# A change to a kernel

A Trainium2 kernel in raw Bass. Each change is traced through the code before it is run; then its result is given, and at the end why.

## The inputs

From the reference program:

~~~python
D_MODEL = 1024
BATCH = 1
SEQ = 512
DEPTH = 1
DEC_BATCH = 1
DEC_SEQ = 512
PAST_LEN = 128
N_HEADS = 8
N_KV_HEADS = 2
Q_GROUP = N_HEADS // N_KV_HEADS
HEAD_DIM = 64
WINDOW = 128
ATTN_BLOCK = 128
ATTN_WIDTH = N_HEADS * HEAD_DIM
KV_WIDTH = N_KV_HEADS * HEAD_DIM
N_FOURIER_GROUPS = 8
FOURIER_GROUP_DIM = 64
FOURIER_WIDTH = N_FOURIER_GROUPS * FOURIER_GROUP_DIM
N_BRANCHES = 2
IN_WIDTH = FOURIER_WIDTH + ATTN_WIDTH + 2 * KV_WIDTH + N_BRANCHES * D_MODEL
PEER_HEADS = 8
PEER_NKEYS = 128
PEER_N_EXPERTS = PEER_NKEYS * PEER_NKEYS
PEER_TOPK = 16
PEER_KEY_DIM = 128
PEER_CHUNK = 128
PLE_DIM = 256
DEEPNORM_ALPHA = (2 * DEPTH) ** 0.25
DEEPNORM_BETA = (8 * DEPTH) ** -0.25
LN_EPS = 1e-5
NEG_INF = -1e30
kernel_name = 'hybrid_fnet_swa_peer_encoder'
_drawn_inputs = setup_inputs
def setup_inputs(seed: int = 0) -> dict:
    key = jax.random.key(seed)
    ks = jax.random.split(key, 24)
    f32 = jnp.float32
    def nrm(k, shape, scale):
        return jax.random.normal(k, shape, f32) * scale
    return {
        'x_prompt': nrm(ks[0], (BATCH, SEQ, D_MODEL), 1.0),
        'x_sample': nrm(ks[1], (DEC_BATCH, DEC_SEQ, D_MODEL), 1.0),
        'p_prompt': nrm(ks[2], (DEPTH, BATCH, SEQ, PLE_DIM), 1.0),
        'p_sample': nrm(ks[3], (DEPTH, DEC_BATCH, DEC_SEQ, PLE_DIM), 1.0),
        'emb_ln_g': 1.0 + nrm(ks[4], (D_MODEL,), 0.02),
        'emb_ln_b': nrm(ks[5], (D_MODEL,), 0.02),
        'w_in': nrm(ks[6], (DEPTH, D_MODEL, IN_WIDTH), D_MODEL ** -0.5),
        'attn_sink': nrm(ks[7], (DEPTH, N_HEADS), 1.0),
        'w_fourier_out': nrm(ks[8], (DEPTH, FOURIER_WIDTH, D_MODEL), FOURIER_WIDTH ** -0.5),
        'w_attn_out': nrm(ks[9], (DEPTH, ATTN_WIDTH, D_MODEL), ATTN_WIDTH ** -0.5),
        'w_out': nrm(ks[10], (DEPTH, D_MODEL, D_MODEL), DEEPNORM_BETA * D_MODEL ** -0.5),
        'ln1_g': 1.0 + nrm(ks[11], (DEPTH, D_MODEL), 0.02),
        'ln1_b': nrm(ks[12], (DEPTH, D_MODEL), 0.02),
        'peer_w_q': nrm(ks[13], (DEPTH, D_MODEL, PEER_HEADS * 2 * PEER_KEY_DIM), D_MODEL ** -0.5),
        'peer_keys': nrm(ks[14], (DEPTH, PEER_HEADS, 2, PEER_NKEYS, PEER_KEY_DIM), PEER_KEY_DIM ** -0.5),
        'peer_u': nrm(ks[15], (DEPTH, PEER_N_EXPERTS, D_MODEL), D_MODEL ** -0.5),
        'peer_v': nrm(ks[16], (DEPTH, PEER_N_EXPERTS, D_MODEL), DEEPNORM_BETA),
        'ple_w_gate': nrm(ks[17], (DEPTH, D_MODEL, D_MODEL), D_MODEL ** -0.5),
        'ple_w_proj': nrm(ks[18], (DEPTH, PLE_DIM, D_MODEL), DEEPNORM_BETA * PLE_DIM ** -0.5),
        'ln2_g': 1.0 + nrm(ks[19], (DEPTH, D_MODEL), 0.02),
        'ln2_b': nrm(ks[20], (DEPTH, D_MODEL), 0.02),
    }
def setup_inputs(seed=0):
    import zlib
    import numpy as np
    out = dict(_drawn_inputs(seed))
    spreads = {}
    factors = {'attn_sink': 6.114, 'ln2_g': 2.835, 'ln2_b': 2.949}
    for name, (base, spread) in spreads.items():
        noise = np.random.default_rng([zlib.crc32(name.encode()), seed]).standard_normal(out[name].shape)
        drawn = base * np.exp(spread * noise) if base else spread * noise
        out[name] = __import__('jax').numpy.asarray(drawn.astype(out[name].dtype))
    for name, factor in factors.items():
        out[name] = (out[name] * factor).astype(out[name].dtype)
    return out
~~~

## The kernel

This version passes the check below. Parts that the changes do not touch are left out, as marked.

~~~python
from contextlib import ExitStack
import concourse.bass as bass
from concourse import mybir
F32 = mybir.dt.float32
F32R = mybir.dt.float32r
U32 = mybir.dt.uint32
ALU = mybir.AluOpType
ACT = mybir.ActivationFunctionType
AX_X = mybir.AxisListType.X
P = 128
SEQS = 2
T = 512
NT = T // P
D = 1024
KD = D // P
HEADS, KV_HEADS, HEAD_DIM = 8, 2, 64
Q_GROUP = HEADS // KV_HEADS
WINDOW = 128
FOURIER = 512
FT = FOURIER // P
GROUP_DIM = 64
PEER_HEADS, NKEYS, TOPK = 8, 128, 16
SIDES = 2 * PEER_HEADS
HK = PEER_HEADS * TOPK
PLE = 256
ALPHA = 2 ** 0.25
LN_EPS = 1e-5
NEG_INF = -1e30
LOWEST = -3.0e38
FQK_TILES = FT + FT + KV_HEADS
V_TILE = FQK_TILES
MERGE_AT = V_TILE + 1
OUT_AT = MERGE_AT + 3 * KD
QUERY_AT = OUT_AT + KD
PLE_AT = QUERY_AT + SIDES
LAYER_TILES = PLE_AT + 2 * (KD // 2 + 1)
EXPERT_TILES = NKEYS
STREAM = LAYER_TILES + EXPERT_TILES
OUTS = NT * 2
CHOICE_TILES = 10
LOOP_TILES = 20
CHOICE_PAIRS = [(0, 2), (2, 4), (4, CHOICE_TILES // 2)]
UNITS = NT * KV_HEADS
BATCH = 8
BATCHES = P // BATCH
SETTLE_TILES = 4
SPREAD_AT = NT * CHOICE_TILES + SETTLE_TILES
LAST_AT = SPREAD_AT + NT * LOOP_TILES
ALONE = 9
G_PIECES = 8
assert G_PIECES <= ALONE
ORDER = []
for at in range(BATCHES):
    ORDER.append(("batch", at))
    before, after = (n * (LOOP_TILES - ALONE) // BATCHES for n in (at, at + 1))
    ORDER += [("tile", e) for e in range(before, after)]
ORDER += [("tile", e) for e in range(LOOP_TILES - ALONE, LOOP_TILES)]
assert len(ORDER) == LOOP_TILES + BATCHES
assert LAST_AT < EXPERT_TILES and (EXPERT_TILES - LAST_AT) % 2 == 0
NORMS = [(0, 0), (0, 1), (1, 0), (0, 2), (1, 1), (1, 2)]
DEEP = 4
AHEAD = 6
EARLY_AT = EXPERT_TILES // 2
assert SEQS == 2 and all(n % DEEP == 0 for n in (EARLY_AT, 2 * NT, SPREAD_AT, LOOP_TILES)) and EXPERT_TILES - LAST_AT == DEEP
def nth_norm(s, which):
    return NORMS.index((s, which))
def key_tiles(blk):
    return [b for b in (blk - 1, blk, blk + 1) if 0 <= b < NT]
def encoder(nc, x, p_t, weights, u_t, v_rows, keys_t, sink, emb_g, emb_b, ln1_g, ln1_b, ln2_g, ln2_b,
            identity, key_iota, group_dft, token_dft, attn_bias, out):
    ln_params = [(emb_g, emb_b), (ln1_g, ln1_b), (ln2_g, ln2_b)]
    with ExitStack() as ctx:
        def sb(name, shape, dt=F32, scope=ctx):
            return scope.enter_context(nc.sbuf_tensor(name, shape, dt))
        def sem(name):
            return ctx.enter_context(nc.semaphore(name))
        act_dram = nc.dram_tensor("act_dram", (SEQS, NKEYS, P, T), F32, kind="Internal").ap()
        g_dram = nc.dram_tensor("g_dram", (SEQS, NKEYS, P, T), F32, kind="Internal").ap()
        ident = sb("ident", [P, P])
        iota = sb("iota", [P, P])
        sinks = sb("sinks", [P, HEADS])
        resid = sb("resid", [P, NT, D])
        ln_gb = sb("ln_gb", [P, 2, D])
        w_raw = sb("w_raw", [P, 2, D])
        w_hi = sb("w_hi", [P, 2, D], F32R)
        w_lo = sb("w_lo", [P, 2, D], F32R)
        xt_hi = sb("xt_hi", [P, KD, T], F32R)
        xt_lo = sb("xt_lo", [P, KD, T], F32R)
        bn = sb("bn", [P, NT, 2, 6])
        mv = sb("mv", [P, NT, 2])
        var_eps = sb("var_eps", [P, NT])
        std = sb("std", [P, NT])
        rstd = sb("rstd", [P, NT])
        with ExitStack() as mix:
            fm_hi = sb("fm_hi", [P, FT, T], F32R, mix)
            fm_lo = sb("fm_lo", [P, FT, T], F32R, mix)
            o_hi = sb("o_hi", [P, FT, T], F32R, mix)
            o_lo = sb("o_lo", [P, FT, T], F32R, mix)
            with ExitStack() as four:
                pq = sb("pq", [P, NT, 2, FOURIER], F32, four)
                dft = sb("dft", [P, 2, NT, T], F32, four)
            m_hi = sb("m_hi", [P, KD, T], F32R, mix)
            m_lo = sb("m_lo", [P, KD, T], F32R, mix)
            gdft = sb("gdft", [P, 2 * P], F32, mix)
            with ExitStack() as att:
                fqk = sb("fqk", [P, 2 * FT, T], F32, att)
                k_half = sb("k_half", [P, KV_HEADS, 2, T], F32, att)
# ... lines 108 to 113 left out
                neg_max = sb("neg_max", [P, 2, Q_GROUP], F32, att)
                sink_ex = sb("sink_ex", [P, 2, Q_GROUP], F32, att)
                row_sum = sb("row_sum", [P, 2, Q_GROUP], F32, att)
                row_inv = sb("row_inv", [P, 2, Q_GROUP], F32, att)
            with ExitStack() as mrg:
                sig = sb("sig", [P, 2, 2, T], F32, mrg)
                gated = sb("gated", [P, 2, 2, T], F32, mrg)
                merged = sb("merged", [P, 2, T], F32, mrg)
        experts = ctx.enter_context(ExitStack())
        act_t = sb("act_t", [P, 2, T], F32, experts)
        u_raw = sb("u_raw", [P, DEEP, D], F32, experts)
        with ExitStack() as route:
            all_t = sb("all_t", [P, 3, T], F32, route)
            gate_hi = sb("gate_hi", [P, T], F32R, route)
            gate_lo = sb("gate_lo", [P, T], F32, route)
            with ExitStack() as choice:
                score = sb("score", [P, NT, SIDES, NKEYS], F32, choice)
                with ExitStack() as query:
                    keys = sb("keys", [P, SIDES, NKEYS], F32, query)
                    q_t = sb("q_t", [P, 2, T], F32, query)
# ... lines 134 to 137 left out
                    ple_t = sb("ple_t", [P, NT, T], F32, query)
                with ExitStack() as pick:
                    tile_sc = sb("tile_sc", [P, SIDES, NKEYS], F32, pick)
                    rest_sc = sb("rest_sc", [P, SIDES, NKEYS], F32, pick)
# ... lines 142 to 159 left out
                g_tile = sb("g_tile", [P, NKEYS, P], F32, spread)
        with ExitStack() as second:
            early = sb("early", [P, NT, D], F32, second)
# ... lines 163 to 171 left out
        ps = ctx.enter_context(nc.psum_tensor("ps", [P, 8, T], F32))
        consts_in, mix_in, keys_in, pt_in = sem("consts_in"), sem("mix_in"), sem("keys_in"), sem("pt_in")
        x_in = [sem(f"x_in{tt}") for tt in range(NT)]
# ... lines 175 to 184 left out
        v_t_copied, v_ps = sem("v_t_copied"), sem("v_ps")
        dft_in, early_moved = sem("dft_in"), sem("early_moved")
        v_copied = sem("v_copied")
        pq_ps, pq_copied, fm_ps, fm_hi_made, fm_lo_made = (
# ... lines 189 to 199 left out
            sem("pt_hi_made"), sem("pt_lo_made"), sem("sig_p_made"), sem("ple_read"), sem("ple_added"))
        tile_copied, tile_read = sem("tile_copied"), sem("tile_read")
        gate_x_made, gate_e_made, chosen_made = sem("gate_x_made"), sem("gate_e_made"), sem("chosen_made")
        chosen_ps, chosen_copied = sem("chosen_ps"), sem("chosen_copied")
        hot_made = sem("hot_made")
        hot_used = sem("hot_used")
        g_copied = sem("g_copied")
        g_stored = sem("g_stored")
        act_made = sem("act_made")
        act_stored = [sem(f"act_stored{k}") for k in range(2)]
        u_in, v_in, act_back, g_back = ([sem(f"{n}{k}") for k in range(DEEP)] for n in ("u_in", "v_in", "act_back", "g_back"))
        ga_made = sem("ga_made")
        a_hi_made, a_lo_made = sem("a_hi_made"), sem("a_lo_made")
        v_hi_made = sem("v_hi_made")
        v_lo_made = [sem(f"v_lo_made{h}") for h in range(2)]
        down_done = sem("down_done")
        out_ps, outs_added = sem("out_ps"), sem("outs_added")
        block = ctx.enter_context(nc.Block())
        def cols_of(tt):
            return slice(tt * P, (tt + 1) * P)
        def slot_free(m):
            return m + 1
        def made(m):
            return m + 3
        def landed(m, slot):
            return 8 * (m - slot) + 16
        def deep_landed(n, slot):
            return 16 // DEEP * (n - slot) + 16
        def slot_left(m, slot):
            return 8 * (m - slot) + 16
        @block.sync
        def _(sp):
            def load_w(m, slot, source):
                sp.wait_ge(w_lo_made[1], slot_free(m))
                sp.dma_start(w_raw[:, slot, :], source).then_inc(w_in[slot], 16)
            def load_layer(s, first, last):
                pairs = (last - first) // 2
                with sp.Fori(0, pairs) as i:
                    for j in range(2):
                        m = s * STREAM + first + j
                        load_w(2 * i + m, m % 2, weights[bass.ds(2 * i + first + j, 1), :, :].rearrange("a p n -> (a p) n"))
                if (last - first) % 2:
                    m = s * STREAM + last - 1
                    load_w(m, m % 2, weights[last - 1])
            def load_ln(s, which):
                use = nth_norm(s, which)
                if use:
                    sp.wait_ge(ln_done, NT * use)
                g, b = ln_params[which]
                for k, row in enumerate((g, b)):
                    sp.dma_start(ln_gb[:, k, :], row.rearrange("(a n) -> a n", a=1).to_broadcast([P, D])).then_inc(gb_in, 16)
            def load_u(s, n, slot):
                sp.wait_ge(w_lo_made[1], made(s * STREAM + LAYER_TILES + n + slot - DEEP))
                sp.dma_start(u_raw[:, slot, :], u_t[bass.ds(n + slot, 1), :, :].rearrange("a p n -> (a p) n")).then_inc(u_in[slot], 16)
            def store_act(s, n, slot):
                sp.wait_ge(act_made, 2 + s * EXPERT_TILES + n + 1)
                sp.dma_start(act_dram[s, bass.ds(n, 1), :, :].rearrange("a p n -> (a p) n"), act_t[:, slot, :]).then_inc(act_stored[slot], 16)
            def first_pass(s, n, e):
                load_u(s, n + e - e % DEEP + DEEP, e % DEEP)
                store_act(s, n + e, e % 2)
            def store_gates(s, tt, piece):
                n = NKEYS // G_PIECES
                rows = slice(piece * n, (piece + 1) * n)
                sp.dma_start(g_dram[s, rows, :, bass.ds(tt * P, P)].rearrange("i j t -> j i t"), g_tile[:, rows, :]).then_inc(g_stored, 16)
            def second_pass(s, n, slot, first=False):
                e0 = s * EXPERT_TILES
                if not first:
                    sp.wait_ge(v_lo_made[1], 2 + e0 + n + slot - DEEP + 1)
                sp.dma_start(v_raw[:, slot, :], v_rows[bass.ds((n + slot) * P, P), :]).then_inc(v_in[slot], 16)
                if not first:
                    sp.wait_ge(ga_made, 2 + e0 + n + slot - DEEP + 1)
                sp.wait_ge(act_stored[slot % 2], 16 + landed(e0 + n + slot, slot % 2))
                sp.dma_start(act_in[:, slot, :], act_dram[s, bass.ds(n + slot, 1), :, :].rearrange("a p n -> (a p) n")).then_inc(act_back[slot], 16)
                sp.dma_start(g_in[:, slot, :], g_dram[s, bass.ds(n + slot, 1), :, :].rearrange("a p n -> (a p) n")).then_inc(g_back[slot], 16)
            sp.sem_inc(g_stored, 16)
            for slot in range(2):
                sp.sem_inc(act_stored[slot], 16)
            sp.dma_start(ident[:], identity).then_inc(consts_in, 16)
            sp.dma_start(iota[:], key_iota).then_inc(consts_in, 16)
            sp.dma_start(sinks[:], sink.to_broadcast([P, HEADS])).then_inc(consts_in, 16)
            for s in range(SEQS):
                base = s * STREAM
                if s == 0:
                    for tt in range(NT):
                        sp.dma_start(resid[:, tt, :], x[s, cols_of(tt), :]).then_inc(x_in[tt], 16)
                        if tt == 0:
                            load_ln(s, 0)
                load_layer(s, AHEAD if s else 0, 8)
                if s:
                    sp.wait_ge(outs_added, s * OUTS)
                sp.dma_start(gdft[:], group_dft).then_inc(mix_in, 16)
                sp.dma_start(bias[:], attn_bias).then_inc(mix_in, 16)
                load_layer(s, 8, MERGE_AT)
                if s:
                    sp.wait_ge(early_moved, NT)
                sp.dma_start(dft[:], token_dft.rearrange("c (t p) n -> p c t n", p=P)).then_inc(dft_in, 16)
                load_ln(s, 1)
                load_layer(s, MERGE_AT, QUERY_AT + 2)
                sp.wait_ge(w_used, made(base + QUERY_AT - 1))
                sp.wait_ge(m_lo_made, 2 + KD * (s + 1))
                sp.dma_start(keys[:], keys_t).then_inc(keys_in, 16)
                sp.dma_start(pt_raw[:], p_t[s]).then_inc(pt_in, 16)
                load_layer(s, QUERY_AT + 2, LAYER_TILES)
                for slot in range(DEEP):
                    load_u(s, 0, slot)
                load_ln(*((1, 0) if s == 0 else (1, 2)))
                with sp.Fori(0, SPREAD_AT // DEEP) as i:
                    for e in range(DEEP):
                        first_pass(s, DEEP * i, e)
                with sp.Fori(0, NT) as tt:
                    n = SPREAD_AT + LOOP_TILES * tt
                    for e in range(LOOP_TILES):
                        if e == LOOP_TILES - ALONE:
                            sp.wait_ge(g_copied, 4 + 2 * BATCHES * (s * NT + tt + 1))
                        if 0 <= e - (LOOP_TILES - ALONE) < G_PIECES:
                            store_gates(s, tt, e - (LOOP_TILES - ALONE))
                        first_pass(s, n, e)
                sp.wait_ge(g_stored, 16 + 16 * G_PIECES * NT * (s + 1))
                sp.wait_ge(hot_used, 2 + NT * BATCHES * (s + 1))
                for slot in range(DEEP):
                    second_pass(s, 0, slot, first=True)
                for e in range(EXPERT_TILES - LAST_AT - 2):
                    store_act(s, LAST_AT + e, e % 2)
                if s + 1 < SEQS:
                    for e in range(2):
                        m = base + STREAM + e
                        load_w(m, m % 2, weights[e])
                for e in range(2):
                    store_act(s, EXPERT_TILES - 2 + e, e)
                if s == 0:
                    for tt in range(NT):
                        sp.dma_start(early[:, tt, :], x[1, cols_of(tt), :]).then_inc(x_in[tt], 16)
                middle = (EARLY_AT + 2 * NT) // DEEP + 1
                with sp.Fori(1, middle) as i:
                    for slot in range(DEEP):
                        second_pass(s, DEEP * i, slot)
                if s == 0:
                    load_ln(0, 2)
                with sp.Fori(middle, EXPERT_TILES // DEEP) as i:
                    for slot in range(DEEP):
                        second_pass(s, DEEP * i, slot)
                if s + 1 < SEQS:
                    load_layer(s + 1, 2, AHEAD)
                for tt in range(NT):
                    sp.wait_ge(ln_done, NT * nth_norm(s, 2) + tt + 1)
                    sp.dma_start(out[s, cols_of(tt), :], resid[:, tt, :]).then_inc(stored[tt], 16)
            for tt in range(NT):
                sp.wait_ge(stored[tt], 16 * SEQS)
        @block.scalar
        def _(act):
            act.sem_inc(fqk_copied, 2)
            act.sem_inc(q_copied, 2)
            act.sem_inc(g_copied, 4)
            act.sem_inc(act_made, 2)
            def split_w(s, m, slot):
                act.wait_ge(w_in[slot], landed(m - s * EXPERT_TILES, slot))
                act.wait_ge(w_used, slot_free(m))
                act.activation(w_hi[:, slot, :], w_raw[:, slot, :], ACT.Copy).then_inc(w_hi_made, 1)
            def deviation(use, tt):
                act.wait_ge(var_made, NT * use + tt + 1)
                act.activation(std[:, tt:tt + 1], var_eps[:, tt:tt + 1], ACT.Sqrt).then_inc(std_made, 1)
            def turn(use, tt):
                for n in (2 * tt, 2 * tt + 1):
                    act.wait_ge(xt_ps, 2 * NT * use + n + 1)
                    act.activation(xt_hi[:, 4 * (n % 2):4 * (n % 2) + 4, cols_of(tt)],
                                   ps[:, n % 4, :].rearrange("p (k t) -> p k t", k=4), ACT.Copy).then_inc(xt_hi_made, 1)
            def norm(use, turns=None, splits=()):
                deviation(use, 0)
                for tt in range(NT):
                    if tt + 1 < NT:
                        deviation(use, tt + 1)
                    for at, s, m in splits:
                        if at == tt:
                            split_w(s, m, m % 2)
                    if turns is not None and tt:
                        turn(turns, tt - 1)
                if turns is not None:
                    turn(turns, NT - 1)
            for s in range(SEQS):
# ... lines 379 to 386 left out
                def fqk_out(n, j):
                    m = base + j
                    if not isinstance(n, int) or n + j:
                        split_w(s, n + m + 1, (m + 1) % 2)
                    act.wait_ge(w_used, made(n + m))
                    act.activation(fqk[:, bass.ds(n + j, 1), :].rearrange("p a t -> p (a t)"), ps[:, 4 + j, :], ACT.Copy).then_inc(fqk_copied, 1)
# ... lines 393 to 412 left out
                if s:
                    act.wait_ge(early_moved, NT)
                for n in range(2 * NT):
                    tt, ch = n // 2, n % 2
# ... lines 417 to 419 left out
                def exps(u):
                    w = P * len(key_tiles(u // 2))
                    act.wait_ge(max_made, UNITS * s + u + 1)
                    for h in range(Q_GROUP):
                        act.activation(probs[:, u % 2, h, 0:w], probs[:, u % 2, h, 0:w], ACT.Exp,
                                       bias=neg_max[:, u % 2, h:h + 1], accum_out=row_sum[:, u % 2, h:h + 1])
                    act.activation(sink_ex[:, u % 2, :], sink_ex[:, u % 2, :], ACT.Exp).then_inc(exp_made, 1)
                def outputs_hi(u):
                    g, blk = u % 2, u // 2
                    act.wait_ge(o_ps, UNITS * s + u + 1)
                    for half in range(2):
                        rows = slice(64 * half, 64 * half + 64)
                        act.activation(o_hi[rows, 2 * g:2 * g + 2, cols_of(blk)],
                                       ps[rows, 3, :].rearrange("p (a b q) -> p a b q", a=2, b=2)[:, :, half, :], ACT.Copy).then_inc(o_hi_made, 1)
# ... lines 434 to 464 left out
                def query(n, j):
                    m = base + QUERY_AT + j
                    if not isinstance(n, int) or n + j:
                        split_w(s, m + 1 + n, (m + 1) % 2)
                    act.wait_ge(w_used, made(m + n))
                    act.wait_ge(key_ps, SIDES * s + n + j + 1)
                    act.activation(q_t[:, j, :], ps[:, 4 + j, :], ACT.Copy).then_inc(q_copied, 1)
                act.wait_ge(keys_in, 16 * (s + 1))
                for j in range(2):
                    query(0, j)
                with act.Fori(1, SIDES // 2) as i:
                    for j in range(2):
                        query(2 * i, j)
                act.wait_ge(pt_in, 16 * (s + 1))
                act.activation(pt_hi[:], pt_raw[:], ACT.Copy).then_inc(pt_hi_made, 1)
                e0 = s * EXPERT_TILES
                mu = base + LAYER_TILES
                def split_u(n, e):
                    act.wait_ge(u_in[e % DEEP], deep_landed(e0 + n + e, e % DEEP))
                    act.wait_ge(w_used, slot_free(mu + n + e))
                    act.activation(w_hi[:, (mu + e) % 2, :], u_raw[:, e % DEEP, :], ACT.Copy).then_inc(w_hi_made, 1)
                for half in range(2):
                    m = base + PLE_AT + 5 * half
                    for k in range(5):
                        if half and k == 4:
                            split_u(0, 0)
                        else:
                            split_w(s, m + k + 1, (m + k + 1) % 2)
                        if k == 3:
                            act.wait_ge(w_used, made(m + k))
                            if half:
                                act.wait_ge(ple_read, 2 * s + 1)
                            act.activation(sig_p[:], ps[:, 0:4, :], ACT.Sigmoid).then_inc(sig_p_made, 1)
                def first_pass(n, e, last=False):
                    if not last:
                        split_u(n, e + 1)
                    elif s + 1 < SEQS:
                        split_w(s + 1, base + STREAM, (base + STREAM) % 2)
                    act.wait_ge(w_used, made(mu + n + e))
                    act.wait_ge(act_stored[e % 2], slot_left(e0 + n + e, e % 2))
                    act.activation(act_t[:, e % 2, :], ps[:, e % 2, :], ACT.Gelu).then_inc(act_made, 1)
                def take_tile(tt):
                    act.wait_ge(key_copied, 2 + SIDES * (s + 1))
                    if s or tt:
                        act.wait_ge(tile_read, NT * s + tt)
                    act.activation(tile_sc[:], score[:, tt, :, :], ACT.Copy).then_inc(tile_copied, 1)
                def chosen_out(tt):
                    act.wait_ge(chosen_ps, NT * s + tt + 1)
                    act.activation(all_t[:, :, cols_of(tt)], ps[:, 2, 0:3 * P].rearrange("p (a t) -> p a t", a=3), ACT.Copy).then_inc(chosen_copied, 1)
                first_pass(0, 0)
# ... lines 515 to 517 left out
                def gate_exps(tt):
                    act.wait_ge(gate_x_made, NT * s + tt + 1)
                    act.activation(gate_e[:], gate_x[:], ACT.Exp).then_inc(gate_e_made, 1)
# ... lines 521 to 530 left out
                for e in range(SETTLE_TILES):
                    first_pass(NT * CHOICE_TILES, e)
                    if e == 1:
                        chosen_out(NT - 1)
                with act.Fori(0, NT) as tt:
                    n = SPREAD_AT + LOOP_TILES * tt
                    for kind, at in ORDER:
# ... lines 538 to 543 left out
                        for half in range(2):
                            t0 = BATCH * at + 4 * half
                            act.activation(g_tile[:, :, t0:t0 + 4].rearrange("p i t -> p t i"),
                                           ps[:, 4 + 2 * (at % 2) + half, :].rearrange("p (t i) -> p t i", t=4), ACT.Copy).then_inc(g_copied, 1)
                for e in range(EXPERT_TILES - LAST_AT - 2):
                    first_pass(LAST_AT, e)
                def second_pass(n, k):
                    act.wait_ge(v_in[k % DEEP], deep_landed(e0 + n + k, k % DEEP))
                    act.wait_ge(down_done, e0 + n + k + 1)
                    act.activation(v_hi[:, k % 2, :], v_raw[:, k % DEEP, :], ACT.Copy).then_inc(v_hi_made, 1)
                    act.wait_ge(ga_made, 2 + e0 + n + k + 1)
                    act.activation(a_hi[:, k % 2, :], ga[:, k % 2, :], ACT.Copy).then_inc(a_hi_made, 1)
                first_pass(LAST_AT, EXPERT_TILES - LAST_AT - 2)
                second_pass(0, 0)
                first_pass(LAST_AT, EXPERT_TILES - LAST_AT - 1, last=True)
                for k in range(1, DEEP):
                    second_pass(0, k)
                with act.Fori(1, EARLY_AT // DEEP) as i:
                    for k in range(DEEP):
                        second_pass(DEEP * i, k)
                for tt in range(NT):
                    second_pass(EARLY_AT, 2 * tt)
                    if s == 0:
                        deviation(nth_norm(1, 0), tt)
                    second_pass(EARLY_AT, 2 * tt + 1)
                with act.Fori((EARLY_AT + 2 * NT) // DEEP, EXPERT_TILES // DEEP) as i:
                    for k in range(DEEP):
                        second_pass(DEEP * i, k)
                if s == SEQS - 1:
                    norm(nth_norm(s, 2))
        @block.gpsimd
        def _(pool):
            for half in range(2):
                pool.sem_inc(w_lo_made[half], 2)
                pool.sem_inc(v_lo_made[half], 2)
            def split(where, lo, hi, raw, made_):
                for half in range(2):
                    here = slice(half * T, (half + 1) * T)
                    pool.tensor_tensor(lo[:, where, here], raw[:, here], hi[:, where, here].bitcast(F32), ALU.subtract).then_inc(made_[half], 1)
            def split_w(m, slot):
                pool.wait_ge(w_hi_made, m + 1)
                split(slot, w_lo, w_hi, w_raw[:, slot, :], w_lo_made)
            for s in range(SEQS):
                e0, first, mu = s * EXPERT_TILES, s * STREAM + (1 if s else 0), s * STREAM + LAYER_TILES
                with pool.Fori(0, (mu - first) // 2) as i:
                    for j in range(2):
                        split_w(2 * i + first + j, (first + j) % 2)
                if (mu - first) % 2:
                    split_w(mu - 1, (mu - 1) % 2)
                with pool.Fori(0, EXPERT_TILES // DEEP) as i:
                    for e in range(DEEP):
                        pool.wait_ge(w_hi_made, DEEP * i + mu + e + 1)
                        split((mu + e) % 2, w_lo, w_hi, u_raw[:, e, :], w_lo_made)
                def split_v(n, e):
                    pool.wait_ge(v_hi_made, n + e0 + e + 1)
                    split(e % 2, v_lo, v_hi, v_raw[:, e, :], v_lo_made)
                split_v(0, 0)
                if s + 1 < SEQS:
                    split_w(mu + EXPERT_TILES, (mu + EXPERT_TILES) % 2)
                for e in range(1, DEEP):
                    split_v(0, e)
                with pool.Fori(1, EXPERT_TILES // DEEP) as i:
                    for e in range(DEEP):
                        split_v(DEEP * i, e)
        @block.vector
        def _(dve):
            dve.sem_inc(m_lo_made, 2)
            dve.sem_inc(key_copied, 2)
            dve.sem_inc(ga_made, 2)
            def statistics(tt, half, where=resid):
                dve.bn_stats(bn[:, tt, half, :], where[:, tt, half * T:(half + 1) * T])
            def variance(tt):
                dve.drain()
                dve.bn_aggr(mv[:, tt, :], bn[:, tt, :, :].rearrange("p a b -> p (a b)"))
                dve.drain()
                dve.tensor_scalar(var_eps[:, tt:tt + 1], mv[:, tt, 1:2], LN_EPS, None, ALU.add).then_inc(var_made, 1)
            def normalised(use, tt, where=resid):
                dve.wait_ge(std_made, NT * use + tt + 1)
                dve.reciprocal(rstd[:, tt:tt + 1], std[:, tt:tt + 1])
                dve.wait_ge(gb_in, 32 * (use + 1))
                there = where[:, tt, :]
                dve.scalar_tensor_tensor(out=there, in0=there, scalar=mv[:, tt, 0:1], in1=ln_gb[:, 0, :], op0=ALU.subtract, op1=ALU.mult)
                dve.drain()
                dve.scalar_tensor_tensor(out=there, in0=there, scalar=rstd[:, tt:tt + 1], in1=ln_gb[:, 1, :],
                                         op0=ALU.mult, op1=ALU.add).then_inc(ln_done, 1)
            def turn(use, tt):
                for n in (2 * tt, 2 * tt + 1):
                    dve.wait_ge(xt_hi_made, 2 * NT * use + n + 1)
                    there = (slice(None), slice(4 * (n % 2), 4 * (n % 2) + 4), cols_of(tt))
                    dve.tensor_tensor(xt_lo[there], ps[:, n % 4, :].rearrange("p (k t) -> p k t", k=4),
                                      xt_hi[there].bitcast(F32), ALU.subtract).then_inc(xt_lo_made, 1)
            def norm(use, prepare, turns=None):
                prepare(0)
                variance(0)
                for tt in range(NT):
                    if tt + 1 < NT:
                        prepare(tt + 1)
                        variance(tt + 1)
                    normalised(use, tt)
                    if turns is not None and tt:
                        turn(turns, tt - 1)
                if turns is not None:
                    turn(turns, NT - 1)
            for s in range(SEQS):
                base = s * STREAM
                def input_in(tt, where=resid):
                    dve.wait_ge(x_in[tt], 16 * (s + 1 if where is resid else s + 2))
                    for half in range(2):
                        statistics(tt, half, where)
# ... lines 653 to 655 left out
                else:
# ... lines 657 to 664 left out
                    for tt in range(NT):
                        dve.wait_ge(stored[tt], 16 * s)
                        dve.tensor_copy(resid[:, tt, :], early[:, tt, :]).then_inc(early_moved, 1)
                for g in range(KV_HEADS):
                    dve.memset(k_half[64:128, g, 0, :], 0.0)
# ... lines 670 to 689 left out
                def normalise(u):
                    w = P * len(key_tiles(u // 2))
                    dve.wait_ge(exp_made, UNITS * s + u + 1)
                    dve.tensor_tensor(row_inv[:, u % 2, :], row_sum[:, u % 2, :], sink_ex[:, u % 2, :], ALU.add)
                    dve.drain()
                    dve.reciprocal(row_inv[:, u % 2, :], row_inv[:, u % 2, :])
                    dve.drain()
                    for h in range(Q_GROUP):
                        d = dve.tensor_scalar(probs[:, u % 2, h, 0:w], probs[:, u % 2, h, 0:w], row_inv[:, u % 2, h:h + 1], None, ALU.mult)
                    d.then_inc(probs_made, 1)
                def outputs_lo(u):
                    g, blk = u % 2, u // 2
                    dve.wait_ge(o_hi_made, 2 * (UNITS * s + u + 1))
                    for half in range(2):
                        rows = slice(64 * half, 64 * half + 64)
                        dve.tensor_tensor(o_lo[rows, 2 * g:2 * g + 2, cols_of(blk)],
                                          ps[rows, 3, :].rearrange("p (a b q) -> p a b q", a=2, b=2)[:, :, half, :],
                                          o_hi[rows, 2 * g:2 * g + 2, cols_of(blk)].bitcast(F32), ALU.subtract).then_inc(o_lo_made, 1)
# ... lines 708 to 736 left out
                def mixed_in(tt, half):
                    there = resid[:, tt, half * T:(half + 1) * T]
                    dve.scalar_tensor_tensor(out=there, in0=there, scalar=ALPHA, in1=ps[:, 4 * half + tt, :], op0=ALU.mult, op1=ALU.add)
                    dve.drain()
                    statistics(tt, half)
# ... lines 742 to 748 left out
                def scores_out(n, j):
                    dve.wait_ge(key_ps, 2 + SIDES * s + n + j + 1)
                    dve.tensor_copy(score[:, :, bass.ds(n + j, 1), :].rearrange("p t a n -> p t (a n)"),
                                    ps[:, 6 + j, :].rearrange("p (t n) -> p t n", t=NT)).then_inc(key_copied, 1)
# ... lines 753 to 838 left out
                        def spread_out(values):
                            return values.unsqueeze(2).to_broadcast([P, BATCH, P])
# ... lines 841 to 849 left out
                def second_pass(n, k):
                    dve.wait_ge(act_back[k % DEEP], deep_landed(e0 + n + k, k % DEEP))
                    dve.wait_ge(g_back[k % DEEP], deep_landed(e0 + n + k, k % DEEP))
                    dve.tensor_tensor(ga[:, k % 2, :], act_in[:, k % DEEP, :], g_in[:, k % DEEP, :], ALU.mult).then_inc(ga_made, 1)
                    dve.wait_ge(a_hi_made, e0 + n + k + 1)
                    dve.tensor_tensor(a_lo[:, k % 2, :], ga[:, k % 2, :], a_hi[:, k % 2, :].bitcast(F32), ALU.subtract).then_inc(a_lo_made, 1)
                with dve.Fori(0, EARLY_AT // DEEP) as i:
# ... lines 857 to 869 left out
                def sums_in(tt):
                    for half in range(2):
                        o = 2 * tt + half
                        there = resid[:, tt, half * T:(half + 1) * T]
                        nth = half * NT + tt
                        if nth < OUTS - 1:
                            dve.wait_ge(out_ps, (OUTS - 1) * s + nth + 1)
                        else:
                            dve.wait_ge(down_done, 2 + e0 + EXPERT_TILES)
                        dve.tensor_tensor(there, ps[:, o, :], there, ALU.add).then_inc(outs_added, 1)
                def experts_in(tt):
                    sums_in(tt)
                    dve.drain()
                    for half in range(2):
                        statistics(tt, half)
# ... lines 885 to 890 left out
        def _(pe):
# ... lines 892 to 895 left out
            def three(where, lh, ll, rh, rl, first, last):
                pe.matmul(where, lh, rh, start=first, stop=False)
                pe.matmul(where, lh, rl, start=False, stop=False)
                return pe.matmul(where, ll, rh, start=False, stop=last)
            def columns(where, m, slot, act_hi, act_lo, k0=0, kn=KD):
                for k in range(kn):
                    if k == 0 or k0 + k == KD // 2:
                        pe.wait_ge(w_lo_made[(k0 + k) // (KD // 2)], made(m))
                    w = slice((k0 + k) * P, (k0 + k + 1) * P)
                    mm = three(where, w_hi[:, slot, w], w_lo[:, slot, w], act_hi[:, k, :], act_lo[:, k, :], k == 0, k == kn - 1)
                return mm
            def rows(bank, m, slot, act_hi, act_lo, k0, first, last):
                for k in range(2):
                    pe.wait_ge(w_lo_made[k], made(m))
                    for tt in range(NT):
                        w = slice(k * T, (k + 1) * T)
                        mm = three(ps[:, bank + tt, :], act_hi[:, k0 + k, cols_of(tt)], act_lo[:, k0 + k, cols_of(tt)],
                                   w_hi[:, slot, w], w_lo[:, slot, w], first and k == 0, last and k == 1)
                return mm
            def half_columns(where, m, act_hi, act_lo, half):
                t = slice(half * T // 2, (half + 1) * T // 2)
                for k in range(KD):
                    if k % (KD // 2) == 0:
                        pe.wait_ge(w_lo_made[k // (KD // 2)], made(m))
                    w = slice(k * P, (k + 1) * P)
                    mm = three(where[:, t], w_hi[:, m % 2, w], w_lo[:, m % 2, w], act_hi[:, k, t], act_lo[:, k, t], k == 0, k == KD - 1)
                return mm
# ... lines 923 to 945 left out
            for s in range(SEQS):
# ... lines 947 to 973 left out
                def fourier_tokens(c, part):
                    if c == 0 and part == 0:
                        pe.wait_ge(dft_in, 16 * (s + 1))
                    if c and part == 0:
                        pe.wait_ge(fm_lo_made, FT * s + c)
                    for tt in range(NT):
                        mm = pe.matmul(ps[:, 7, :], pq[:, tt, part, cols_of(c)], dft[:, part, tt, :],
                                       start=(part == 0 and tt == 0), stop=(part == 1 and tt == NT - 1))
                    if part:
                        mm.then_inc(fm_ps, 1)
# ... lines 984 to 1037 left out
                def query(n, j):
                    m = base + QUERY_AT + j
                    pe.wait_ge(q_copied, SIDES * s + n + j + 1)
                    columns(ps[:, 4 + j, :], m + n, m % 2, xt_hi, xt_lo).then_inc(w_used, 1)
                def key_scores(n, j):
                    pe.wait_ge(q_copied, 2 + SIDES * s + n + j + 1)
                    pe.wait_ge(key_copied, SIDES * s + n + j + 1)
                    for tt in range(NT):
                        mm = pe.matmul(ps[:, 6 + j, cols_of(tt)], q_t[:, j, cols_of(tt)],
                                       keys[:, bass.ds(n + j, 1), :].rearrange("p a n -> p (a n)"), start=True, stop=True)
                    mm.then_inc(key_ps, 1)
# ... lines 1049 to 1074 left out
                def first_pass(n, e):
                    pe.wait_ge(act_made, e0 + n + e + 1)
                    columns(ps[:, e % 2, :], mu + n + e, (mu + e) % 2, xt_hi, xt_lo).then_inc(w_used, 1)
                def turn_chosen(tt):
                    pe.wait_ge(chosen_made, NT * s + tt + 1)
                    if tt:
                        pe.wait_ge(chosen_copied, NT * s + tt)
                    for k in range(3):
                        mm = pe.transpose(ps[:, 2, cols_of(k)], chosen[:, k, :], ident[:])
                    mm.then_inc(chosen_ps, 1)
# ... lines 1085 to 1110 left out
                with pe.Fori(0, (EXPERT_TILES - LAST_AT) // 2) as i:
                    for e in range(2):
                        first_pass(LAST_AT + 2 * i, e)
                pe.wait_ge(act_made, 2 + e0 + EXPERT_TILES)
                pe.wait_ge(g_copied, 4 + 2 * NT * BATCHES * (s + 1))
                def second_pass(n, slot, first=False, last=False):
                    pe.wait_ge(a_lo_made, e0 + n + 1)
                    for half in range(2):
                        pe.wait_ge(v_lo_made[half], 2 + e0 + n + 1)
                        for tt in range(NT):
                            here = slice(half * T, (half + 1) * T)
                            mm = three(ps[:, 2 * tt + half, :], a_hi[:, slot, cols_of(tt)], a_lo[:, slot, cols_of(tt)],
                                       v_hi[:, slot, here], v_lo[:, slot, here], first, last)
                            if last and half * NT + tt < OUTS - 1:
                                mm.then_inc(out_ps, 1)
                    mm.then_inc(down_done, 1)
# ... lines 1127 to 1133 left out
def _column_tile(np, w, columns):
    k = w.shape[0] // P
    return w[:, columns].reshape(k, P, -1).transpose(1, 0, 2).reshape(P, -1)
def _row_tile(np, w, k, half):
    return w[2 * k * P:2 * (k + 1) * P, half * T:(half + 1) * T].reshape(2, P, T).transpose(1, 0, 2).reshape(P, -1)
# ... lines 1139 to 1173 left out
def kernel(x_prompt, x_sample, p_prompt, p_sample, emb_ln_g, emb_ln_b, w_in, attn_sink, w_fourier_out, w_attn_out,
# ... lines 1175 to 1195 left out
    args = [nc.dram_tensor(name, a.shape, mybir.dt.from_np(a.dtype), kind="ExternalInput").ap() for name, a in arrays.items()]
    out = nc.dram_tensor("out_y", (SEQS, T, D), F32, kind="ExternalOutput").ap()
# ... lines 1198 to 1201 left out
~~~

## The check

Each version is built for the chip and then run in the instruction-level simulator with its race detector on. The run must end, and the outputs must be finite and agree with the reference within bounds. A version can fail by a data race, a semaphore race, a deadlock, NaN or inf, wrong values, a read of memory that it has not written, or a refusal by the build. The simulator fills memory that was never written with NaN and refuses most reads of bytes that still belong to an earlier tile.

## Change 1, to the kernel above

~~~diff
--- before.py
+++ after.py
@@ -81,7 +81,6 @@
         sinks = sb("sinks", [P, HEADS])
         resid = sb("resid", [P, NT, D])
         ln_gb = sb("ln_gb", [P, 2, D])
-        w_raw = sb("w_raw", [P, 2, D])
         w_hi = sb("w_hi", [P, 2, D], F32R)
         w_lo = sb("w_lo", [P, 2, D], F32R)
         xt_hi = sb("xt_hi", [P, KD, T], F32R)
@@ -91,6 +90,9 @@
         var_eps = sb("var_eps", [P, NT])
         std = sb("std", [P, NT])
         rstd = sb("rstd", [P, NT])
+        with ExitStack() as layer:
+            w_raw = sb("w_raw", [P, 2, D], F32, layer)
+        act_t = sb("act_t", [P, DEEP, T])
         with ExitStack() as mix:
             fm_hi = sb("fm_hi", [P, FT, T], F32R, mix)
             fm_lo = sb("fm_lo", [P, FT, T], F32R, mix)
@@ -120,7 +122,6 @@
                 gated = sb("gated", [P, 2, 2, T], F32, mrg)
                 merged = sb("merged", [P, 2, T], F32, mrg)
         experts = ctx.enter_context(ExitStack())
-        act_t = sb("act_t", [P, 2, T], F32, experts)
         u_raw = sb("u_raw", [P, DEEP, D], F32, experts)
         with ExitStack() as route:
             all_t = sb("all_t", [P, 3, T], F32, route)
@@ -206,7 +207,7 @@
         g_copied = sem("g_copied")
         g_stored = sem("g_stored")
         act_made = sem("act_made")
-        act_stored = [sem(f"act_stored{k}") for k in range(2)]
+        act_stored = [sem(f"act_stored{k}") for k in range(DEEP)]
         u_in, v_in, act_back, g_back = ([sem(f"{n}{k}") for k in range(DEEP)] for n in ("u_in", "v_in", "act_back", "g_back"))
         ga_made = sem("ga_made")
         a_hi_made, a_lo_made = sem("a_hi_made"), sem("a_lo_made")
@@ -225,8 +226,8 @@
             return 8 * (m - slot) + 16
         def deep_landed(n, slot):
             return 16 // DEEP * (n - slot) + 16
-        def slot_left(m, slot):
-            return 8 * (m - slot) + 16
+        def slot_left(n, slot):
+            return 16 // DEEP * (n - slot) + 16
         @block.sync
         def _(sp):
             def load_w(m, slot, source):
@@ -256,7 +257,7 @@
                 sp.dma_start(act_dram[s, bass.ds(n, 1), :, :].rearrange("a p n -> (a p) n"), act_t[:, slot, :]).then_inc(act_stored[slot], 16)
             def first_pass(s, n, e):
                 load_u(s, n + e - e % DEEP + DEEP, e % DEEP)
-                store_act(s, n + e, e % 2)
+                store_act(s, n + e, e % DEEP)
             def store_gates(s, tt, piece):
                 n = NKEYS // G_PIECES
                 rows = slice(piece * n, (piece + 1) * n)
@@ -268,11 +269,11 @@
                 sp.dma_start(v_raw[:, slot, :], v_rows[bass.ds((n + slot) * P, P), :]).then_inc(v_in[slot], 16)
                 if not first:
                     sp.wait_ge(ga_made, 2 + e0 + n + slot - DEEP + 1)
-                sp.wait_ge(act_stored[slot % 2], 16 + landed(e0 + n + slot, slot % 2))
+                sp.wait_ge(act_stored[slot], 16 + deep_landed(e0 + n + slot, slot))
                 sp.dma_start(act_in[:, slot, :], act_dram[s, bass.ds(n + slot, 1), :, :].rearrange("a p n -> (a p) n")).then_inc(act_back[slot], 16)
                 sp.dma_start(g_in[:, slot, :], g_dram[s, bass.ds(n + slot, 1), :, :].rearrange("a p n -> (a p) n")).then_inc(g_back[slot], 16)
             sp.sem_inc(g_stored, 16)
-            for slot in range(2):
+            for slot in range(DEEP):
                 sp.sem_inc(act_stored[slot], 16)
             sp.dma_start(ident[:], identity).then_inc(consts_in, 16)
             sp.dma_start(iota[:], key_iota).then_inc(consts_in, 16)
@@ -290,8 +291,6 @@
                 sp.dma_start(gdft[:], group_dft).then_inc(mix_in, 16)
                 sp.dma_start(bias[:], attn_bias).then_inc(mix_in, 16)
                 load_layer(s, 8, MERGE_AT)
-                if s:
-                    sp.wait_ge(early_moved, NT)
                 sp.dma_start(dft[:], token_dft.rearrange("c (t p) n -> p c t n", p=P)).then_inc(dft_in, 16)
                 load_ln(s, 1)
                 load_layer(s, MERGE_AT, QUERY_AT + 2)
@@ -319,16 +318,16 @@
                 for slot in range(DEEP):
                     second_pass(s, 0, slot, first=True)
                 for e in range(EXPERT_TILES - LAST_AT - 2):
-                    store_act(s, LAST_AT + e, e % 2)
+                    store_act(s, LAST_AT + e, e % DEEP)
+                for e in range(2):
+                    store_act(s, EXPERT_TILES - 2 + e, DEEP - 2 + e)
+                if s == 0:
+                    for tt in range(NT):
+                        sp.dma_start(early[:, tt, :], x[1, cols_of(tt), :]).then_inc(x_in[tt], 16)
                 if s + 1 < SEQS:
-                    for e in range(2):
-                        m = base + STREAM + e
-                        load_w(m, m % 2, weights[e])
-                for e in range(2):
-                    store_act(s, EXPERT_TILES - 2 + e, e)
-                if s == 0:
-                    for tt in range(NT):
-                        sp.dma_start(early[:, tt, :], x[1, cols_of(tt), :]).then_inc(x_in[tt], 16)
+                    for slot in range(DEEP):
+                        sp.wait_ge(act_stored[slot], 16 + 16 // DEEP * EXPERT_TILES * (s + 1))
+                    load_layer(s + 1, 0, 2)
                 middle = (EARLY_AT + 2 * NT) // DEEP + 1
                 with sp.Fori(1, middle) as i:
                     for slot in range(DEEP):
@@ -498,11 +497,9 @@
                 def first_pass(n, e, last=False):
                     if not last:
                         split_u(n, e + 1)
-                    elif s + 1 < SEQS:
-                        split_w(s + 1, base + STREAM, (base + STREAM) % 2)
                     act.wait_ge(w_used, made(mu + n + e))
-                    act.wait_ge(act_stored[e % 2], slot_left(e0 + n + e, e % 2))
-                    act.activation(act_t[:, e % 2, :], ps[:, e % 2, :], ACT.Gelu).then_inc(act_made, 1)
+                    act.wait_ge(act_stored[e % DEEP], slot_left(e0 + n + e, e % DEEP))
+                    act.activation(act_t[:, e % DEEP, :], ps[:, e % 2, :], ACT.Gelu).then_inc(act_made, 1)
                 def take_tile(tt):
                     act.wait_ge(key_copied, 2 + SIDES * (s + 1))
                     if s or tt:
@@ -556,9 +553,11 @@
                 first_pass(LAST_AT, EXPERT_TILES - LAST_AT - 2)
                 second_pass(0, 0)
                 first_pass(LAST_AT, EXPERT_TILES - LAST_AT - 1, last=True)
-                for k in range(1, DEEP):
+                for k in range(1, 2 * DEEP):
                     second_pass(0, k)
-                with act.Fori(1, EARLY_AT // DEEP) as i:
+                if s + 1 < SEQS:
+                    split_w(s + 1, base + STREAM, (base + STREAM) % 2)
+                with act.Fori(2, EARLY_AT // DEEP) as i:
                     for k in range(DEEP):
                         second_pass(DEEP * i, k)
                 for tt in range(NT):
@@ -597,12 +596,12 @@
                 def split_v(n, e):
                     pool.wait_ge(v_hi_made, n + e0 + e + 1)
                     split(e % 2, v_lo, v_hi, v_raw[:, e, :], v_lo_made)
-                split_v(0, 0)
+                with pool.Fori(0, 2) as i:
+                    for e in range(DEEP):
+                        split_v(DEEP * i, e)
                 if s + 1 < SEQS:
                     split_w(mu + EXPERT_TILES, (mu + EXPERT_TILES) % 2)
-                for e in range(1, DEEP):
-                    split_v(0, e)
-                with pool.Fori(1, EXPERT_TILES // DEEP) as i:
+                with pool.Fori(2, EXPERT_TILES // DEEP) as i:
                     for e in range(DEEP):
                         split_v(DEEP * i, e)
         @block.vector
~~~

### Trace

1. Hunks in order.
- `w_raw` moves into a scope `layer` that closes at once. `act_t` becomes `[P, DEEP, T]` and follows it; the old `act_t` in `experts` goes.
- `act_stored` becomes four semaphores, and `slot_left` steps by 16 // DEEP.
- The SP `first_pass`, the SP `second_pass` wait and the initial increments use four slots.
- SP loses `early_moved` before the `dft` load.
- The SP tail issues tiles 124 to 127 to slots 0 to 3, then `early`, then four waits on `act_stored`, then `load_layer(s + 1, 0, 2)`.
- ACT: `split_w` leaves the last `first_pass`; Gelu writes slot `e % DEEP`; `second_pass` 0 to 7 precede `split_w`; the loop starts at 2.
- Pool: `split_v` 0 to 7, then `split_w`, then the loop from 2.

2. Layout. `w_raw` takes 2 × 1024 × 4 = 8192 bytes and `act_t` takes 4 × 512 × 4 = 8192 bytes. With the first scope closed, `act_t` takes those bytes. The base B of `mix` and `experts` is unchanged: 8192 bytes left before it and 8192 came in. `experts` now begins with `u_raw` at B to B+16384, and `route` and `second` move down 4096 bytes to B+16384. Space does not grow.

3. Can Gelu of tile 0 overwrite `w_raw` still in use? The constants give MERGE_AT 11, QUERY_AT 43, PLE_AT 59, LAYER_TILES 69, STREAM 197. The last layer tile is 68. Gelu 0 waits `w_used` at `made(69)`, and the matmuls of tile 69 wait `w_lo_made` at `made(69)`, which Pool raises after the split of tile 68. ACT read tile 68 earlier in its own order. No load into `w_raw` remains outstanding, since each was waited on through `w_in`. For s = 1 the same holds at mu = 266. Closed by `act.wait_ge(w_used, made(mu + n + e))`.

4. Can the next `w_raw` load overwrite an activation still to be stored? Per sequence each slot gets 32 stores, 512 counts, plus the initial 16. SP waits for 16 + 4 × 128 = 528 on all four, which is the full count. Each store itself waited on `act_made`, so the Gelu writes are ordered too. The later `load_layer(s + 1, 2, AHEAD)` comes after this on SP.

5. Can partial increments of two stores meet a wait? The Trainium skill's DMA page warns of exactly that when two DMAs in flight share a semaphore. Tile 4 in slot 0 waits `slot_left` = 4 × 4 + 16 = 32, the initial 16 and all of store 0. Store 4 waits on that Gelu, so one store per semaphore is in flight. Middle, tile 64: 272 = 16 + 16 stores × 16. Tile 124: 512 = 16 + 31 × 16. Tile 128 of s = 1: 528. The read back of tile n waits 16 + 4 × (n − slot) + 16: tile 0 gives 32, tile 127 gives 528. These are full counts.

6. Do the writer and storer agree on slots? CHOICE_TILES is 10, which is not a multiple of four, and some choice calls on ACT are left out. The unchanged `split_u` already takes `u_raw[:, e % DEEP, :]` with `deep_landed(e0 + n + e, e % DEEP)`, so a call with n off a multiple of four would already take the wrong `u` tile. The printed bases 0, 40, 44 + 20·tt and 124 are multiples of four. SP stores 124, 125 with 0, 1 and 126, 127 with `DEEP - 2 + e` = 2, 3. PSUM still uses `e % 2` on PE and ACT.

7. Can the tail deadlock? ACT runs Gelu 126, `second_pass(0, 0)`, Gelu 127, then passes 1 to 7. Pass 0 needs `v_in[0]`, `act_back` and `g_back`, which SP issues before store 124. SP then issues all four stores and waits for them; these need only Gelus 124 to 127, none of which needs anything SP issues later. `load_w(197)` needs `w_lo_made[1]` at 198 and `load_w(198)` at 199, reached by Pool at tiles 195 and 196 in its first-pass loop. SP goes on to `v` tile 4, waiting `v_lo_made[1]` at 3 (tile 0 split) and `ga_made` at 3. So ACT's passes 4 to 7 get their data.

8. Do ACT and Pool agree on order? ACT makes `v_hi` 0 to 7, then `w_hi` 197; Pool splits `v` 0 to 7, then waits `w_hi_made` at 198. Slots of `v_raw` are `k % DEEP` on ACT and `e` on Pool, with i = 0, 1. Then both resume at 8. Pass 7 waits `down_done` at 8, for tiles 0 to 5 with the initial two; PE needs only `a_lo` and `v_lo`, not the weight split. `split_w` waits `w_in[1]` at 8 × (69 − 1) + 16 = 560: 34 odd layer tiles give 544, and this load gives 560. For tile 198, slot 0 needs 576: 35 × 16 + 16. The `w_hi` slot 1 is free by `slot_free(197)` = 198.

9. Does the lost `early_moved` wait expose `dft`? `fm_hi` to `o_lo` fill B to B+32768, `pq` B+32768 to B+49152, `dft` B+49152 to B+65536. `early`, first in `second`, lies at B+16384 to B+32768. It meets `o_hi` and `o_lo`, not `dft`. The other tensors of `second` are left out in part, but SP has already waited `outs_added` at OUTS, whose last sum follows `down_done` at 130; so their matmul reads are over, and with them the splits and products that fed those matmuls.

10. Are `o_hi` and `o_lo` safe over `early` in s = 1? ACT waits `early_moved` before the eight-trip loop that precedes `outputs_hi`, so `o_hi` follows the copies. `o_lo` waits on `o_hi_made` and is on the copying engine.

11. The 4096-byte shift elsewhere. `u_raw` now lies over `fm_hi` and `fm_lo`; its first load waits for the split of tile 65, which implies tile 63's matmuls, past the merge. `keys` moves to B+59392, over the end of `m_lo`, `gdft` and the start of `sig`; its load waits on `w_used` through tile 42 and on the full `m_lo_made`. `second` and `route` move together, so `early`, still behind the `g_stored` and `hot_used` waits, meets the same tensors there as before. Moving it ahead of `load_w` drops only waits on weight splits.

12. Legality: ACT writes float32 SBUF from PSUM, and the DMAs touch SBUF and DRAM only. No new name is read before it is written.

13. Weighed together, no step leaves a fault. The riskiest new access is the `w_raw` load over `act_t`, closed by `sp.wait_ge(act_stored[slot], 16 + 16 // DEEP * EXPERT_TILES * (s + 1))`. The left-out lines of `second` and of the choice loop leave some doubt. The version is expected to pass.

Verdict before the run: it passes the check (chance of passing: 88 in 100).

### Result

The version passed the check.

## Why change 1 passed

A near version was refused by the build:

~~~text
AssertionError: ran out of SBUF while allocating tensor g_tile (dt.float32[128, 128, 128]); need 65536B, have 61952B (base=167392, top=229344)
  line 1198, in kernel: encoder(nc, *args, out)
  line 160, in encoder: g_tile = sb("g_tile", [P, NKEYS, P], F32, spread)
  line 74, in sb: return scope.enter_context(nc.sbuf_tensor(name, shape, dt))
~~~

From that version to this one (the hunks that bear on the fault; one other is left out):

~~~diff
--- before.py
+++ after.py
@@ -82,5 +82,4 @@
         resid = sb("resid", [P, NT, D])
         ln_gb = sb("ln_gb", [P, 2, D])
-        w_raw = sb("w_raw", [P, 2, D])
         w_hi = sb("w_hi", [P, 2, D], F32R)
         w_lo = sb("w_lo", [P, 2, D], F32R)
@@ -92,4 +91,7 @@
         std = sb("std", [P, NT])
         rstd = sb("rstd", [P, NT])
+        with ExitStack() as layer:
+            w_raw = sb("w_raw", [P, 2, D], F32, layer)
+        act_t = sb("act_t", [P, DEEP, T])
         with ExitStack() as mix:
             fm_hi = sb("fm_hi", [P, FT, T], F32R, mix)
@@ -121,5 +123,4 @@
                 merged = sb("merged", [P, 2, T], F32, mrg)
         experts = ctx.enter_context(ExitStack())
-        act_t = sb("act_t", [P, DEEP, T], F32, experts)
         u_raw = sb("u_raw", [P, DEEP, D], F32, experts)
         with ExitStack() as route:
@@ -321,8 +320,4 @@
                 for e in range(EXPERT_TILES - LAST_AT - 2):
                     store_act(s, LAST_AT + e, e % DEEP)
-                if s + 1 < SEQS:
-                    for e in range(2):
-                        m = base + STREAM + e
-                        load_w(m, m % 2, weights[e])
                 for e in range(2):
                     store_act(s, EXPERT_TILES - 2 + e, DEEP - 2 + e)
@@ -330,4 +325,8 @@
                     for tt in range(NT):
                         sp.dma_start(early[:, tt, :], x[1, cols_of(tt), :]).then_inc(x_in[tt], 16)
+                if s + 1 < SEQS:
+                    for slot in range(DEEP):
+                        sp.wait_ge(act_stored[slot], 16 + 16 // DEEP * EXPERT_TILES * (s + 1))
+                    load_layer(s + 1, 0, 2)
                 middle = (EARLY_AT + 2 * NT) // DEEP + 1
                 with sp.Fori(1, middle) as i:
@@ -499,6 +498,4 @@
                     if not last:
                         split_u(n, e + 1)
-                    elif s + 1 < SEQS:
-                        split_w(s + 1, base + STREAM, (base + STREAM) % 2)
                     act.wait_ge(w_used, made(mu + n + e))
                     act.wait_ge(act_stored[e % DEEP], slot_left(e0 + n + e, e % DEEP))
@@ -557,7 +554,9 @@
                 second_pass(0, 0)
                 first_pass(LAST_AT, EXPERT_TILES - LAST_AT - 1, last=True)
-                for k in range(1, DEEP):
+                for k in range(1, 2 * DEEP):
                     second_pass(0, k)
-                with act.Fori(1, EARLY_AT // DEEP) as i:
+                if s + 1 < SEQS:
+                    split_w(s + 1, base + STREAM, (base + STREAM) % 2)
+                with act.Fori(2, EARLY_AT // DEEP) as i:
                     for k in range(DEEP):
                         second_pass(DEEP * i, k)
@@ -598,10 +597,10 @@
                     pool.wait_ge(v_hi_made, n + e0 + e + 1)
                     split(e % 2, v_lo, v_hi, v_raw[:, e, :], v_lo_made)
-                split_v(0, 0)
+                with pool.Fori(0, 2) as i:
+                    for e in range(DEEP):
+                        split_v(DEEP * i, e)
                 if s + 1 < SEQS:
                     split_w(mu + EXPERT_TILES, (mu + EXPERT_TILES) % 2)
-                for e in range(1, DEEP):
-                    split_v(0, e)
-                with pool.Fori(1, EXPERT_TILES // DEEP) as i:
+                with pool.Fori(2, EXPERT_TILES // DEEP) as i:
                     for e in range(DEEP):
                         split_v(DEEP * i, e)
~~~

The riskiest spot is the shared memory. `w_raw` sits in `layer`, a scope that closes at once, so `act_t` takes its 8192 bytes; a next-sequence weight load must not land on an activation still being stored. On SP, `sp.wait_ge(act_stored[slot], 16 + 16 // DEEP * EXPERT_TILES * (s + 1))` wants 528 on each of four semaphores for s = 0: the initial 16 and all 32 stores at 16. Only then comes `load_layer(s + 1, 0, 2)`. In the other direction Gelu waits `w_used` at `made(mu + n + e)`, which comes after every layer tile was split.

That wait needs Gelu 127, so ACT's split of tile 197 had to leave the last `first_pass`: before that Gelu it would wait for a load that waits for the Gelu (not run). ACT and Pool both put it after `v` tiles 0 to 7.

The near version kept `w_raw` apart and put the doubled `act_t` in `experts`. The message gives 65536 bytes needed for `g_tile` and 61952 left: 3584 short. The overlay gives back 8192, which by that base leaves 4608 to spare. The deciding rules, capacity from the message and the waits from the code, both hold.

The trace in hindsight. Steps 3, 4 and 7 decide it: layer tiles are finished with before Gelu 0, all stores are complete at 528 before the new load, and the moved split closes no cycle. Step 2 rightly has `route` and `second` 4096 bytes lower, but forms no total; the message lets it be formed: base 167392 less 8192 is 159200, leaving 70144 for `g_tile`.

Step 6 rested on the unseen choice calls and inferred their slots from `split_u`; step 9 rested on unseen tensors of `second`, covered by the `outs_added` wait. Step 8's two initial counts on `down_done` are inferred too, their increment not being printed. The pass shows no fault in these under the simulator; it settles nothing about a chip.

To carry over. When two buffers are laid over each other to fit SBUF, check a full-count completion wait in each direction, then check that the delayed load does not hold up an instruction its own wait depends on, on every engine that shares the order.
